# A change to a kernel

A Trainium2 kernel in Tile. Each change is traced through the code before it is run; then its result is given, and at the end why.

## The inputs

From the reference program:

~~~python
D_MODEL = 1024
BATCH = 1
SEQ = 256
DEPTH = 1
N_MEM = 256
NORM_EPS = 1e-6
NEG_INF = -1e30
MIX_WIDTH = D_MODEL
MOBA_WIDTH = MIX_WIDTH // 2
RET_WIDTH = MIX_WIDTH - MOBA_WIDTH
MOBA_HEAD_DIM = 64
MOBA_HEADS = MOBA_WIDTH // MOBA_HEAD_DIM
MOBA_BLOCK = 256
MOBA_TOPK = 3
MOBA_Q_BLOCK = 32
ROPE_THETA = 500000.0
ROPE_DIM = MOBA_HEAD_DIM // 4
RET_HEADS = 4
RET_V_DIM = RET_WIDTH // RET_HEADS
RET_QK_DIM = RET_V_DIM // 2
RET_CHUNK = 128
RET_THETA = 10000.0
CROSS_HEADS = 4
CROSS_HEAD_DIM = D_MODEL // CROSS_HEADS
D_FF = -(-8 * D_MODEL // (3 * 256)) * 256
W_MQ = MOBA_WIDTH
W_MK = MOBA_WIDTH
W_MV = MOBA_WIDTH
W_RQ = RET_HEADS * RET_QK_DIM
W_RK = RET_HEADS * RET_QK_DIM
W_RV = RET_WIDTH
W_RG = RET_WIDTH
IN_PROJ_WIDTH = W_MQ + W_MK + W_MV + W_RQ + W_RK + W_RV + W_RG
kernel_name = "hymba_moba_retnet_sandwich_layer"
_drawn_inputs = setup_inputs
def setup_inputs(seed: int = 0) -> dict:
    key = jax.random.key(seed)
    ks = jax.random.split(key, 16)
    def w(k, shape, fan_in):
        return jax.random.normal(k, shape, jnp.float32) * (fan_in ** -0.5)
    def gain(k):
        return 1.0 + 0.05 * jax.random.normal(k, (DEPTH, D_MODEL), jnp.float32)
    return {
        "x": jax.random.normal(ks[0], (BATCH, SEQ, D_MODEL), jnp.float32),
        "mem": jax.random.normal(ks[1], (BATCH, N_MEM, D_MODEL), jnp.float32),
        "g_pre_mix": gain(ks[2]),
        "w_in": w(ks[3], (DEPTH, D_MODEL, IN_PROJ_WIDTH), D_MODEL),
        "w_out": w(ks[4], (DEPTH, MIX_WIDTH, D_MODEL), MIX_WIDTH),
        "g_post_mix": gain(ks[5]),
        "g_pre_cross": gain(ks[6]),
        "g_mem": gain(ks[7]),
        "w_cq": w(ks[8], (DEPTH, D_MODEL, D_MODEL), D_MODEL),
        "w_ckv": w(ks[9], (DEPTH, D_MODEL, 2 * D_MODEL), D_MODEL),
        "w_co": w(ks[10], (DEPTH, D_MODEL, D_MODEL), D_MODEL),
        "g_post_cross": gain(ks[11]),
        "g_pre_ffn": gain(ks[12]),
        "w_gate_up": w(ks[13], (DEPTH, D_MODEL, 2 * D_FF), D_MODEL),
        "w_down": w(ks[14], (DEPTH, D_FF, D_MODEL), D_FF),
        "g_post_ffn": gain(ks[15]),
    }
def setup_inputs(seed=0):
    import zlib
    import numpy as np
    out = dict(_drawn_inputs(seed))
    spreads = {}
    factors = {}
    for name, (base, spread) in spreads.items():
        noise = np.random.default_rng([zlib.crc32(name.encode()), seed]).standard_normal(out[name].shape)
        drawn = base * np.exp(spread * noise) if base else spread * noise
        out[name] = __import__('jax').numpy.asarray(drawn.astype(out[name].dtype))
    for name, factor in factors.items():
        out[name] = (out[name] * factor).astype(out[name].dtype)
    return out
~~~

## The kernel

This version passes the check below. Parts that the changes do not touch are left out, as marked.

~~~python
from contextlib import ExitStack
import concourse.bass as bass
import concourse.tile as tile
from concourse import mybir
from concourse._compat import with_exitstack
F32 = mybir.dt.float32
F32R = mybir.dt.float32r
BF16 = mybir.dt.bfloat16
AF = mybir.ActivationFunctionType
ALU = mybir.AluOpType
AX = mybir.AxisListType
P = 128
D = 1024
EPS = 1e-6
MOBA_HEADS = 8
RET_HEADS = 4
CROSS_HEADS = 4
RING = 9
RAW = 6
FFN_Q = 64
HOMES = {1: ('kT', 'ret', 'qv', '21'), 2: ('qv', 'kT', 'ret', '21'), 3: ('qv', 'kT', 'ret', '21'), 4: ('kT', 'qv', 'ret', '12')}
SEVEN = tuple(HOMES)
ON_CHIP = (3, 4, 2, 1)
HOME_LOADS = "late-pool"
USE = 'r20 r21 d0 1:1 d1 1:2 1:5 d2 1:6 1:3 d3 1:7 d20 1:4 2:1 d21 2:2 d4 2:5 2:6 2:3 2:7 d5 2:4 3:1 3:2 d7 d9 d6 d8 3:5 3:6 3:3 3:7 d10 3:4 d11 d12 d13 d14 4:1 4:5 4:2 4:6 4:3 4:7 d15 4:4'.split()
SPLIT = 'r20 r21 d0 1:1 1:2 d1 1:5 d2 1:3 1:6 d3 1:7 1:4 d20 2:1 2:2 d4 d21 2:5 2:3 2:6 2:4 2:7 d5 3:2 3:1 d7 d6 d9 d8 3:5 3:3 3:6 3:4 3:7 d10 d12 d11 d14 d13 4:1 4:2 4:5 4:6 4:3 d15 4:7 4:4'.split()
DOWN_END = (16, 17, 18, 19)
FIRST_OUT = (0, 512, 768, 1024)
LAST_OUT = (0, 768, 1024)
ROW_TILES = tuple(int(what[1:]) for what in USE if what[0] == "r")
ROWS_AT = FFN_Q + 8
SEVEN_AT = ROWS_AT + 2 * len(ROW_TILES)
DOWN_AT = SEVEN_AT + 8 * len(SEVEN)
WAIT = {
    "cpb0": 2, "cpb1": 1, "cpv0": 7, "cpv1": 1, "cu0": 3, "cu1": 4, "ex_c0": 2, "ex_c1": 1, "ex_m00": 0,
    "ex_m10": 0, "ex_m11": 5, "f0_0": 8, "f0_1": 5, "g_add": 1, "g_silu": 5, "gate0": 3, "gate1": 6,
    "gp1": 5, "gp2": 0, "k_add": 0, "k_hl": 3, "lag": 2, "ret": 9, "low": 6, "mq": 0, "mb": 0, "mrow": 4, "ms": 21, "mst": 5,
    "nm_c0": 6, "nm_c1": 7, "nm_m00": 5, "nm_m10": 5, "nm_m11": 5, "pace": 58, "pv1": 2, "q_hl": 1, "ro0": 7,
    "ro1": 8, "rope_k0": 4, "rope_k1": 10, "rope_q0": 5, "rope_q1": 8, "rope_r0": 4, "rope_r1": 9, "rs": 0,
    "sc_c0": 0, "sc_c1": 0, "u0": 4, "u1": 3, "u2": 2, "u_add": 4, "u_mul": 4, "u_hl": 4, "xa_cross0": 0, "xa_cross1": 1,
    "xa_mix0": 8, "xa_mix1": 4, "near": 18, "now": 5, "sum": 3, "ts": 2, "ts0": 1, "ts1": 3, "s_silu": 4, "s_t0": 4, "s_mul": 1, "s_t1": 1, "xd": 4, "xh_cross0": 1, "xh_cross1": 1, "xh_mix0": 2, "xh_mix1": 2, "xn0": 2, "xn1": 2, "hold0": 1, "hold": 2, "hold_low": 3,
    "xs": 11, "fg0": 4, "fg1": 0, "xw_cross0": 4, "xw_cross1": 3, "xw_mix0": 4, "xw_mix1": 0,
}
WARM = 9
EARLY = 4
C_ID, C_MASK, C_MCOS, C_MSIN, C_RCOS, C_RSIN, C_DEC, C_END = 0, 128, 384, 416, 448, 576, 704, 1728
@with_exitstack
def tile_hybrid_layer(
    ctx: ExitStack,
    tc: tile.TileContext,
    gx: bass.AP,
    memT: bass.AP,
    x: bass.AP,
    mem: bass.AP,
    gpost: bass.AP,
    consts: bass.AP,
    weights: bass.AP,
    out: bass.AP,
):
    nc = tc.nc
    ctx.enter_context(tc.manual_schedule())
    cpool = ctx.enter_context(tc.tile_pool(name="cpool", bufs=1))
    hlp = ctx.enter_context(tc.tile_pool(name="hlp", bufs=RING))
    rawp = ctx.enter_context(tc.tile_pool(name="rawp", bufs=RAW))
    stp = ctx.enter_context(tc.tile_pool(name="stp", bufs=1))
    t2k = ctx.enter_context(tc.tile_pool(name="t2k", bufs=7))
    p4 = ctx.enter_context(tc.tile_pool(name="p4", bufs=2))
    pt4 = ctx.enter_context(tc.tile_pool(name="pt4", bufs=3))
    actp = ctx.enter_context(tc.tile_pool(name="actp", bufs=1))
    sm = ctx.enter_context(tc.tile_pool(name="sm", bufs=12))
    psS = ctx.enter_context(tc.tile_pool(name="psS", bufs=1, space=bass.MemoryType.PSUM))
    psB = ctx.enter_context(tc.tile_pool(name="psB", bufs=3, space=bass.MemoryType.PSUM))
    psC = ctx.enter_context(tc.tile_pool(name="psC", bufs=1, space=bass.MemoryType.PSUM))
    def tok(t):
        return slice(t * P, (t + 1) * P)
    def tmp2k(name):
        return t2k.tile([P, 512], F32, tag="t2k", name=name)
    def small(name):
        return sm.tile([P, 8], F32, tag="sm", name=name)
    turn = [0]
    def accS(name, slot=None):
        if slot is None:
            slot = turn[0]
            turn[0] = (slot + 1) % 4
        return psS.tile([P, 512], F32, tag=f"S{slot}", name=name)
    def accB(name):
        return psB.tile([P, 512], F32, tag="B", name=name)
    def accC(name):
        return psC.tile([P, 4, P], F32, tag="C", name=name)
    cst = cpool.tile([P, C_DEC], F32, tag="cst", name="cst")
    xg = cpool.tile([P, 288], F32, tag="xg", name="xg")
    gp = xg[:, 0:32].rearrange("p (g k) -> p g k", g=4)
    x_sb = cpool.tile([P, 2, D], F32, tag="x", name="x_sb")
    junk = cpool.tile([P, D], BF16, tag="junk", name="junk")
    mhalf = cpool.tile([P, 8], F32, tag="mhalf", name="mhalf")
    ident = cst[:, C_ID:C_ID + P]
    mcos = cst[:, C_MCOS:C_MCOS + 32].rearrange("p (t d) -> p t d", t=2)
    msin = cst[:, C_MSIN:C_MSIN + 32].rearrange("p (t d) -> p t d", t=2)
    rcos = cst[:, C_RCOS:C_RCOS + 128].rearrange("p (t d) -> p t d", t=2)
    rsin = cst[:, C_RSIN:C_RSIN + 128].rearrange("p (t d) -> p t d", t=2)
    T = {}
    rstd = {}
    emitted = set()
    def need(*keys):
        missing = [k for k in keys if k not in emitted]
        assert not missing, missing
    def st_tile(name, tag):
        T[f"{name}_k"] = stp.tile([P, 8, 512], F32R, tag=tag, name=name)
        T[name] = T[f"{name}_k"].rearrange("p k (s m) -> p s k m", s=2)
    raws, hls = {}, {}
    items = [("w", q) for q in range(FFN_Q)]
    queue = []
    sums = {}
    def load_home(engine, g, home, part, w):
        if part == 0:
            sums[(g, home)] = actp.tile([P, 2, D], F32, tag=home, name=f"sum_{home}{g}")
        engine.dma_start(sums[(g, home)][:, part, :], weights[w])
    def load_weight():
        if not queue:
            return
        q = queue.pop(0)
        kind, w = items[q][:2]
        if kind == "w":
            raws[q] = rawp.tile([P, D], F32, tag="raw", name=f"raw{q}")
            nc.sync.dma_start(raws[q], weights[w])
        else:
            for key in firsts[q]:
                if key[:2] not in follows:
                    load_home(nc.sync, *key)
            load_weight()
    homes = {}
    ringed = []
    split_at = {}
    ret_kept = [1000, 1000]
    beside = {}
    firsts, follows, released = {}, {}, {}
    def free_home(q, i):
        if len(ringed) < RING or last_use[ringed[-RING]] + WAIT["lag"] <= i:
            return "hl"
        if q >= FFN_Q and ("oT", 7, 1) in emitted:
            for tag in ("qv", "kT", "ret") if q < FFN_Q + 8 else ("ret",) if not ret_kept[0] - WAIT["ret"] < q <= ret_kept[1] else ():
                if tag not in homes or last_use[homes[tag]] + WAIT["lag"] <= i:
                    return tag
        return None
    def split_weight(q, parts=1, home="hl"):
        kind = items[q][0]
        if kind == "w":
            raw = raws.pop(q)
        else:
            g, tag, part = items[q][2:5]
            raw = sums[(g, tag)][:, part, :]
        if home == "hl":
            ringed.append(q)
            h = hlp.tile([P, 2, D], F32R, tag="hl", name=f"hl{q}")
        else:
            homes[home] = q
            h = actp.tile([P, 2, D], F32R, tag=home, name=f"hl{q}")
        w = D // parts
        for i in range(parts):
            n = slice(i * w, (i + 1) * w)
            nc.scalar.activation(h[:, 0, n], raw[:, n], AF.Copy)
            nc.vector.tensor_tensor(out=h[:, 1, n], in0=raw[:, n], in1=h[:, 0, n].bitcast(F32), op=ALU.subtract)
        hls[q] = h
        split_at[q] = step_no[0]
        if kind != "w":
            plus, more = items[q][5:7]
            if plus is not None:
                nc.vector.tensor_tensor(out=raw, in0=raw, in1=sums[(g, plus)][:, part, :], op=ALU.add)
            if more is not None:
                nc.gpsimd.dma_start(raw, weights[more], accum_op=ALU.add)
            for key in released.get(q, ()):
                load_home(nc.gpsimd if HOME_LOADS == "late-pool" else nc.sync, *key)
        if kind == "w":
            load_weight()
    def inv_rms(key, ss0, ss1=None, n=1):
        v = small(f"v_{key}")
        if ss1 is None:
            nc.vector.tensor_scalar(v[:, :n], ss0, EPS, None, op0=ALU.add)
        else:
            nc.vector.tensor_scalar(v[:, :n], ss0, ss1, EPS, op0=ALU.add, op1=ALU.add)
        r = cpool.tile([P, 8], F32, tag=f"r_{key}", name=f"r_{key}")
        nc.gpsimd.tensor_tensor(out=r[:, :n], in0=v[:, :n], in1=mhalf[:, :n], op=ALU.pow)
        rstd[key] = r
        return r
    def mean_square(dst, src, n):
        nc.scalar.activation(junk[:, :n], src, AF.Square, scale=1.0 / 32.0, accum_out=dst)
    def gain_split(name, g, src, k):
        dst, cols = T[name], slice(0, 256)
        emitted.update(((name, k, 0), (name, k, 1)))
        nc.scalar.activation(dst[:, 0, k, cols], src, AF.Copy, scale=gp[:, g, k:k + 1])
        nc.vector.scalar_tensor_tensor(dst[:, 1, k, cols], src, gp[:, g, k:k + 1], dst[:, 0, k, cols].bitcast(F32),
                                       op0=ALU.mult, op1=ALU.subtract)
    def split4(name, k0, t, c, n=4):
        dst = T[name][:, 0] if name == "fT" else T[name]
        nc.scalar.activation(dst[:, 0, k0:k0 + n, tok(t)], c[:, :n, :], AF.Copy)
        nc.vector.tensor_tensor(out=dst[:, 1, k0:k0 + n, tok(t)], in0=c[:, :n, :],
                                in1=dst[:, 0, k0:k0 + n, tok(t)].bitcast(F32), op=ALU.subtract)
        emitted.update((name, k, t) for k in range(k0, k0 + n))
    def evac(dst, acc, r):
        nc.scalar.activation(dst, acc, AF.Copy, scale=r)
    def row_rms(key):
        T[f"R_{key}"] = cpool.tile([P, 256], F32, tag="R", name=f"R_{key}")
        c = accC(f"c_R_{key}")
        for t in range(2):
            nc.tensor.transpose(c[:, t, :], rstd[f"{key}{t}"][:, 0:1].to_broadcast([P, P]), ident)
        nc.scalar.activation(T[f"R_{key}"], c[:, 0:2, :].rearrange("p t k -> p (t k)"), AF.Copy)
    active = []
    step_no = [0]
    resumed = [0]
    def spawn(gen, wait=0):
        active.append([step_no[0] + wait, gen])
    def run_side():
        for item in list(active):
            while item[0] <= step_no[0]:
                resumed[0] += 1
                try:
                    item[0] = step_no[0] + next(item[1])
                except StopIteration:
                    active.remove(item)
                    break
    def moba_qk(kind, t, acc):
        nat = tmp2k(f"nat_{kind}{t}")
        evac(nat, acc, rstd[f"x{t}"][:, 0:1])
# ... lines 224 to 240 left out
    def softmax_unit(key, n, keys, scale, fill, row=None, finish=None, after=None):
# ... lines 242 to 248 left out
        p = p4.tile([P, D], F32, tag="p4", name=f"p_{key}")
# ... lines 250 to 269 left out
        if finish is None:
            pt = pt4.tile([P, 8, P], F32, tag="pt4", name=f"ptT_{key}")
# ... lines 272 to 283 left out
    def masked_banks(t, g):
        keys = P * (t + 1)
        mask = cst[:, C_MASK + 256 - keys:C_MASK + 256]
        T[f"s_m{t}{g}"] = [accS(f"s_m{t}{g}{e}", e) for e in range(2)]
        wide = mask[:, None, :].to_broadcast([P, 512 // keys, keys])
        one, two = [s.rearrange("p (h k) -> p h k", k=keys) for s in T[f"s_m{t}{g}"]]
        nc.scalar.activation(one, wide, AF.Copy)
        nc.vector.tensor_copy(two, wide)
        yield 0
    def moba_unit(t, g, after=None):
# ... lines 294 to 310 left out
    def moba_units():
        yield from moba_unit(0, 0, masked_banks(1, 0))
        yield WAIT["u1"]
        yield from moba_unit(1, 0, masked_banks(1, 1))
        yield WAIT["u2"]
        yield from moba_unit(1, 1)
# ... lines 317 to 389 left out
        on = tmp2k(f"on{t}")
# ... lines 391 to 395 left out
    def ret_gate(t, acc):
        sg = tmp2k(f"rsg{t}")
        nc.scalar.activation(sg, acc, AF.Silu, scale=rstd[f"x{t}"][:, 0:1])
        on = T[f"ron{t}"]
        nc.vector.tensor_tensor(out=on, in0=on, in1=sg, op=ALU.mult)
        yield WAIT[f"gate{t}"]
        c = accC(f"c_ro{t}")
        for j in range(4):
            nc.tensor.transpose(c[:, j, :], on[:, j * P:(j + 1) * P], ident)
        split4("mixT", 4, t, c)
    posts = {}
    def load_gpost(i, wait=0):
        if wait:
            yield wait
        g = cpool.tile([P, D], F32, tag="gpost", name=f"gpost{i}")
        nc.sync.dma_start(g, gpost[i:i + 1, :].to_broadcast([P, D]))
        T["gpost"] = g
        yield 0
    def post_half(stage, t, half, acc):
        key = f"{stage}{t}"
        if key not in posts:
            posts[key] = (small(f"ss_{key}"), [None, None])
        ss, cg = posts[key]
        mean_square(ss[:, half:half + 1], acc, 512)
        cg[half] = tmp2k(f"cg_{key}{half}")
        nc.vector.tensor_tensor(out=cg[half], in0=acc, in1=T["gpost"][:, half * 512:(half + 1) * 512], op=ALU.mult)
    def post_add(stage, t):
        ss, cg = posts.pop(f"{stage}{t}")
        r = inv_rms(f"p_{stage}{t}", ss[:, 0:1], ss[:, 1:2])
        for half in range(2):
            xs = x_sb[:, t, half * 512:(half + 1) * 512]
            nc.vector.scalar_tensor_tensor(xs, cg[half], r[:, 0:1], xs, op0=ALU.mult, op1=ALU.add)
    def post_and_pre(stage, t, g, dst_name, key):
# ... lines 429 to 434 left out
        dst = T[dst_name]
        src = x_sb[:, t, :]
        if stage == "cross":
            src = p4.tile([P, D], F32, tag="p4", name=f"xn{t}")
# ... lines 439 to 455 left out
        if stage == "cross" and t == 1 and SEVEN:
            spawn(token_sums(), WAIT["ts"])
    def tri(dst, a, b, start, stop):
        nc.tensor.matmul(dst, a[0], b[0], start=start, stop=False, skip_group_check=True)
        nc.tensor.matmul(dst, a[0], b[1], start=False, stop=False, skip_group_check=True)
        nc.tensor.matmul(dst, a[1], b[0], start=False, stop=stop, skip_group_check=True)
    def hi_lo(hi, lo, src):
        nc.scalar.activation(hi, src, AF.Copy)
        nc.vector.tensor_tensor(out=lo, in0=src, in1=hi.bitcast(F32), op=ALU.subtract)
    def half_tiles(name):
        return [pt4.tile([P, 4, 256], F32R, tag="pt4", name=f"{name}{i}") for i in range(2)]
    def cross_unit(t):
        def fill(s):
            qh, ql, kh, kl = T["cqh"], T["cql"], T["ckh"], T["ckl"]
            for h in range(4):
                for kk in range(2):
                    k = 2 * h + kk
                    tri(s[h // 2][:, (h % 2) * 256:(h % 2 + 1) * 256],
                        (qh[:, k, tok(t)], ql[k // 4][:, k % 4, tok(t)]), (kh[:, k, :], kl[:, k, :]), kk == 0, kk == 1)
                if h == 1:
                    yield WAIT[f"sc_c{t}"]
            emitted.add(f"cs{t}")
        def finish(b, src):
            if "pth" not in T:
                need("cs0", "cs1")
                T["pth"] = actp.tile([P, 8, 256], F32R, tag="ret", name="pth")
                T["ptl"] = half_tiles("ptl")
            hi_lo(T["pth"][:, 4 * b:4 * b + 4, tok(t)], T["ptl"][b][:, :, tok(t)], src)
            emitted.add(f"pc{t}{b}")
        return softmax_unit(f"c{t}", 4, 256, 0.0625, fill, rstd[f"x1{t}"], finish)
    def cross_pv(hp):
        need(f"pc0{hp}", f"pc1{hp}")
        for pair in range(2):
            a = accS(f"co{hp}{pair}").rearrange("p (j q) -> p j q", j=2)
            k0 = 4 * hp + 2 * pair
            h = k0 // 2
            for i in range(2):
                n = slice((k0 + i) * P, (k0 + i + 1) * P)
                for mb in range(2):
                    tri(a[:, i, :], (T["cvh"][:, mb, n], T["cvl"][:, mb, n]),
                        (T["pth"][:, 2 * h + mb, :], T["ptl"][hp][:, 2 * pair + mb, :]), mb == 0, mb == 1)
            hi_lo(T["oT"][:, 0, k0:k0 + 2, :], T["oT"][:, 1, k0:k0 + 2, :], a)
            emitted.update(("oT", k0 + i, t) for i in range(2) for t in range(2))
            if pair == 0:
                yield WAIT[f"cpb{hp}"]
    def ffn_up(t, acc):
        f = tmp2k(f"f0_{t}")
        nc.vector.tensor_tensor(out=f, in0=acc, in1=T[f"sg0_{t}"], op=ALU.mult)
        yield WAIT[f"f0_{t}"]
        c = accC(f"c_f0_{t}")
        for i in range(4):
            nc.tensor.transpose(c[:, i, :], f[:, i * P:(i + 1) * P], ident)
        split4("fT", 0, t, c)
    def ffn_gate(t, acc):
        sg = tmp2k(f"sg0_{t}")
        nc.scalar.activation(sg, acc, AF.Silu)
        T[f"sg0_{t}"] = sg
        yield 0
    def ffn_gate_T(i, acc):
        buf = tmp2k(f"sg{i}")
        T[f"sg{i}"] = buf
        sg = buf[:, 0:256]
        nc.scalar.activation(sg, acc[:, 256:512], AF.Copy)
        yield WAIT["g_add"]
        nc.vector.tensor_tensor(out=sg, in0=acc[:, 0:256], in1=sg, op=ALU.add)
        yield WAIT["g_silu"]
        nc.scalar.activation(sg, sg, AF.Silu)
        emitted.add(f"sg{i}")
    def ffn_up_T(i, acc):
        buf = T.pop(f"sg{i}")
        f = buf[:, 256:512]
        nc.scalar.activation(f, acc[:, 256:512], AF.Copy)
        yield WAIT["u_add"]
        nc.vector.tensor_tensor(out=f, in0=acc[:, 0:256], in1=f, op=ALU.add)
        yield WAIT["u_mul"]
        need(f"sg{i}")
        nc.vector.tensor_tensor(out=f, in0=f, in1=buf[:, 0:256], op=ALU.mult)
        yield WAIT["u_hl"]
        if i == 20:
            T["f5"] = p4.tile([P, 2, 2, 256], F32R, tag="p4", name="f5")
        dst = T["f5"] if i >= 20 else T["fT"][:, (i // 4) % 2]
        hi_lo(dst[:, 0, i % 4, :], dst[:, 1, i % 4, :], f)
        emitted.update(("fT", i, t) for t in range(2))
        if i < 20:
            emitted.difference_update(("fT", i - 8, t) for t in range(2))
    def token_sums():
        T["comb"] = [(pt4 if i < 3 else p4).tile([P, 2, 4, P], F32R, tag="pt4" if i < 3 else "p4", name=f"comb{i}")
# ... lines 543 to 548 left out
            nc.vector.tensor_tensor(out=pair, in0=T["x2T"][:, 0, ks, :].bitcast(F32), in1=T["x2T"][:, 1, ks, :].bitcast(F32),
                                    op=ALU.add)
# ... lines 551 to 560 left out
    def token_operand(m, i):
        plain_k = {1: (2 * i, 0), 2: (2 * i + 1, 0), 4: (2 * i + 1, 1)}
        if m in plain_k:
            k, t = plain_k[m]
            return T["x2T"][:, 0, k, tok(t)], T["x2T"][:, 1, k, tok(t)]
        need(f"comb{i}")
        c = {7: 0, 5: 1, 6: 2, 3: 3}[m]
        return T["comb"][i][:, 0, c, :], T["comb"][i][:, 1, c, :]
    def f_store(g, t, f):
        c = accC(f"c_f{g}_{t}")
        for i in range(4):
            nc.tensor.transpose(c[:, i, :], f[:, i * P:(i + 1) * P], ident)
        dst = T["fT"][:, g % 2]
        nc.scalar.activation(dst[:, 0, :, tok(t)], c, AF.Copy)
        nc.vector.tensor_tensor(out=dst[:, 1, :, tok(t)], in0=c, in1=dst[:, 0, :, tok(t)].bitcast(F32), op=ALU.subtract)
        emitted.update(("fT", 4 * g + i, t) for i in range(4))
        emitted.difference_update(("fT", 4 * g - 8 + i, t) for i in range(4))
# ... lines 578 to 605 left out
    def final(t, n):
        nc.sync.dma_start(out[tok(t), n], x_sb[:, t, n])
# ... lines 608 to 630 left out
    def out_done(c, t, acc):
        post_half("mix", t, c, acc)
        if c == 1:
            spawn(post_and_pre("mix", t, 1, "x1T", "x1"))
            if t == 1:
                spawn(load_gpost(1, WAIT["gp1"]))
    def k_done(i, acc):
        kf = tmp2k(f"kf{i}")[:, 0:256]
        nc.scalar.activation(kf, acc[:, 256:512], AF.Copy)
        yield WAIT["k_add"]
        nc.vector.tensor_tensor(out=kf, in0=acc[:, 0:256], in1=kf, op=ALU.add)
        nc.vector.tensor_tensor(out=kf, in0=kf, in1=T["R_mem"], op=ALU.mult)
        yield WAIT["k_hl"]
        hi_lo(T["ckh"][:, i, :], T["ckl"][:, i, :], kf)
    def cq_done(i, acc):
        qf = tmp2k(f"qf{i}")[:, 0:256]
        nc.scalar.activation(qf, acc[:, 256:512], AF.Copy)
        yield WAIT["k_add"]
        nc.vector.tensor_tensor(out=qf, in0=acc[:, 0:256], in1=qf, op=ALU.add)
        yield WAIT["k_hl"] if i < 7 else WAIT["q_hl"]
        hi_lo(T["cqh"][:, i, :], T["cql"][i // 4][:, i % 4, :], qf)
        emitted.add(f"cq{i}")
        if i == 7:
            need(*[f"cq{k}" for k in range(8)])
            for t in range(2):
                spawn(cross_unit(t), WAIT[f"cu{t}"])
    def v_done(c, t, acc):
        if "cvh" not in T:
            need("cs0", "cs1")
            T["cvh"] = actp.tile([P, 2, D], F32R, tag="kT", name="cvh")
            T["cvl"] = actp.tile([P, 2, D], F32R, tag="qv", name="cvl")
        n = slice(c * 512, (c + 1) * 512)
        r = rstd[f"mem{t}"][:, 0:1]
        evac(T["cvh"][:, t, n], acc, r)
        nc.vector.scalar_tensor_tensor(T["cvl"][:, t, n], acc, r, T["cvh"][:, t, n].bitcast(F32), op0=ALU.mult,
                                       op1=ALU.subtract)
        if t == 1:
            spawn(cross_pv(c), WAIT[f"cpv{c}"])
    def co_done(c, t, acc):
        post_half("cross", t, c, acc)
        if c == 1:
            spawn(post_and_pre("cross", t, 3, "x2T", "x2"))
            if t == 1:
                spawn(load_gpost(2, WAIT["gp2"]))
# ... lines 675 to 689 left out
    def last_done(a, b, src):
        if not ends:
            T["cg"] = p4.tile([P, D], F32, tag="p4", name="cg_ffn1")
# ... lines 693 to 708 left out
    nq = [0]
    def col_steps(order, tiles, done, st, skip=0):
        count, seen = {}, {}
        for c, _ in order:
            count[c] = count.get(c, 0) + 1
        base = nq[0]
        nq[0] += len(order)
        seqs = [(i, t) for ts in tiles for i in range(len(order)) for t in ts]
        for i, t in seqs:
            c, kp = order[i]
            s = seen.get((c, t), 0)
            seen[(c, t)] = s + 1
            if i < skip:
                continue
            steps.append(("col", base + i, t, st, kp, (c, t), s == 0, s + 1 == count[c], done))
    def row_steps(tiles, done, st):
        for i in tiles:
            for half in range(2):
                steps.append(("row", nq[0], half, st, i, done))
            nq[0] += 1
    def plain(chunks):
        return [(c, kp) for c in chunks for kp in range(4)]
    both = [(0, 1)]
    first_then = [(0,), (1,)]
    starts = {}
    def mark(name):
        starts[name] = len(steps)
    mark("in")
    early = [(c, kp) for kp in range(4) for c in (0, 1)]
    for q in range(EARLY):
        for c in range(2):
            steps.append(("first", q, c))
            if q == 0 and c == 0:
                steps.append(("none", 0))
    col_steps(early, both, in_done, "xT", EARLY)
    for c in range(2, 6):
        col_steps(plain([c]), both, in_done, "xT")
    mark("out")
    for c in range(2):
        col_steps([(c, kp) for kp in (2, 3, 0, 1)], both, out_done, "mixT")
    mark("k")
    row_steps(range(8), k_done, "memT")
    mark("cq")
    row_steps(range(8), cq_done, "x1T")
    mark("v")
    col_steps(plain([0, 1]), both, v_done, "memT")
    mark("co")
    col_steps([(0, 0), (0, 1), (1, 0), (1, 1), (0, 2), (0, 3), (1, 2), (1, 3)], first_then, co_done, "oT")
    mark("ffn")
    def gu_first(c, t, acc):
        if c == 0:
            spawn(ffn_gate(t, acc), WAIT[f"fg{t}"])
        else:
            spawn(ffn_up(t, acc))
    def gu_done(i, acc):
        return ffn_up_T(i - 100, acc) if i >= 100 else ffn_gate_T(i, acc)
    col_steps(plain([0, 1]), first_then, gu_first, "x2T")
    items += [("w", q) for q in range(FFN_Q, FFN_Q + 8)]
    def add(q_item):
        items.append(q_item)
        return len(items) - 1
    def seven_items(g, w0):
        b = {"11": w0, "12": w0 + 2, "21": w0 + 4, "22": w0 + 6}
        one, two, three = HOMES[g][:3]
        held = HOMES[g][3] if three else None
        here = g in ON_CHIP
        plus = {1: three if held == "12" else None, 5: two if here else None, 6: three if held == "21" else None,
                3: three if held == "12" else None}
        more = {1: "12", 5: "22", 6: "21", 3: "12"}
        chain = {m: (kind, w, home, plus.get(m), None if plus.get(m) else more.get(m))
                 for m, kind, w, home in ((1, "first", "11", one), (3, "first", "22", two), (5, "sum", None, one),
                                          (6, "sum", None, one), (7, "sum", None, two), (4, "sum", None, one))}
        if held == "21":
            chain[2] = ("first", "21", three, None, None)
# ... lines 783 to 786 left out
        for m, (kind, source, home, plus, more) in chain.items():
# ... lines 788 to 791 left out
    def seven_step(g, m, part, q):
        acc = {1: "X", 6: "X", 7: "X", 4: "X", 2: "Z", 5: "Y", 3: "Y"}[m]
        begin = part == 0 and m in (1, 2, 5)
        steps.append(("seven", q, g, m, part, acc, begin))
# ... lines 796 to 805 left out
    for what in USE:
        if what[0] == "r":
            for up in range(2):
                for half in range(2):
                    steps.append(("row", place[what][up], half, "x2T", int(what[1:]) + 100 * up, gu_done))
        elif what[0] == "d":
            k = int(what[1:])
            for t in range(2):
                steps.append(("down", place[what], t, k // 4, k % 4, (0, 1)))
        else:
            for part in range(2):
                seven_step(int(what[0]), int(what[2]), part, place[what][part])
    blocks = [(place[f"d{k}"], k) for k in DOWN_END]
    for q, k in blocks:
        steps.append(("down", q, 0, k // 4, k % 4, (0, 1)))
    for half, piece in ((1, (0, 256)), (0, (0, 512)), (1, (256, 512))):
        for q, k in blocks:
            steps.append(("down", q, 1, k // 4, k % 4, (half,), piece))
    NQ = len(items)
    kept = [q for q, item in enumerate(items) if item[0] != "w" and "ret" in (item[3], item[5])]
    if kept:
        ret_kept[:] = kept[0], kept[-1]
    loads, last_read = {}, {}
    for q, item in enumerate(items):
        if item[0] == "w":
            continue
        kind, w, g, home, part, plus = item[:6]
        if kind == "first":
            firsts[q] = [(g, home, part, w)]
            if (g, home, part) in beside:
                firsts[q].append((g, beside[(g, home, part)][0], part, beside[(g, home, part)][1]))
            for key in firsts[q]:
                loads.setdefault(key[:2], []).append(key)
        for h in (home, plus):
            if h:
                last_read[(g, h)] = q
    if HOME_LOADS != "early":
        for home in ("kT", "qv", "ret"):
            users = [key for key in loads if key[1] == home]
            for a, b in zip(users, users[1:]):
                follows[b] = a
                released.setdefault(last_read[a], []).extend(sorted(loads[b], key=lambda k: k[2]))
    last_use, first_use = {}, {}
    for i, s in enumerate(steps):
        last_use[s[1]] = i
        first_use.setdefault(s[1], i)
    due = {NQ: len(steps)}
    for q in reversed(range(NQ)):
        due[q] = min(first_use[q], due[q + 1] - 1)
    after = {}
    for q, item in enumerate(items):
        if item[0] == "sum":
            after[q] = max(p for p in range(q) if items[p][0] != "w" and items[p][2:5] == item[2:5])
    nc.gpsimd.memset(mhalf, -0.5)
    raws[0] = rawp.tile([P, D], F32, tag="raw", name="raw0")
    nc.scalar.dma_start(raws[0][:, 0:512], weights[0, :, 0:512])
    xr = [p4.tile([P, 4, 256], F32, tag="p4", name=f"xr{i}") for i in range(2)]
    nc.scalar.dma_start(xr[0][:, 1, :], gx[:, 288:544])
    nc.scalar.preload_act_table(AF.Exp)
    warm = accC("warm").rearrange("p j k -> p (j k)")
    def one(n):
        return nc.const_aps.tensor(1.0, [P, n], BF16)
    for _ in range(WARM):
        nc.tensor.matmul(warm, one(P), one(512), start=True, stop=True)
    qv = actp.tile([P, 2048], F32, tag="qv", name="qv")
    T["qT"] = qv[:, 0:1024].rearrange("p (j m) -> p j m", j=4)
    T["mv"] = qv[:, 1024:2048].rearrange("p (t d) -> p t d", t=2)
    kr = actp.tile([P, 2048], F32, tag="kT", name="kr")
    T["kT"] = kr[:, 0:1024].rearrange("p (j m) -> p j m", j=4)
    T["rqT"] = kr[:, 1024:1536].rearrange("p (j m) -> p j m", j=2)
    T["rkT"] = kr[:, 1536:2048].rearrange("p (j m) -> p j m", j=2)
    rvd = actp.tile([P, 2048], F32, tag="ret", name="rvd")
    T["rv"] = rvd[:, 0:1024].rearrange("p (t d) -> p t d", t=2)
    T["decay"] = rvd[:, 1024:2048].rearrange("p (h i) -> p h i", h=RET_HEADS)
    st_tile("xT", "stA")
    st_tile("mixT", "stB")
    raws[1] = rawp.tile([P, D], F32, tag="raw", name="raw1")
    nc.sync.dma_start(xg, gx[:, 0:288])
    nc.sync.dma_start(raws[0][:, 512:1024], weights[0, :, 512:1024])
    nc.sync.dma_start(raws[1][:, 0:512], weights[1, :, 0:512])
    nc.sync.dma_start(raws[1][:, 512:1024], weights[1, :, 512:1024])
    nc.sync.dma_start(xr[0][:, 2:4, :], gx[:, 544:1056].rearrange("p (k m) -> p k m", k=2))
    queue[:] = [q for q in range(2, len(items)) if items[q][0] in ("w", "first")]
    load_weight()
    load_weight()
    nc.sync.dma_start(xr[1], gx[:, 1056:2080].rearrange("p (k m) -> p k m", k=4))
    load_weight()
    def x_split(*ks):
        for k in ks:
            gain_split("xT", 0, xr[k // 4][:, k % 4, :], k)
    def mem_stats():
        mn = []
        for t in range(2):
            m = pt4.tile([P, D], F32, tag="pt4", name=f"memn{t}")
            nc.sync.dma_start(m, mem[tok(t), :])
            mn.append(m)
        nc.sync.dma_start(rvd[:, 1024:2048], consts[:, C_DEC:])
        spawn(load_gpost(0))
        yield WAIT["mst"]
        for t in range(2):
            ss = small(f"ss_mem{t}")
            mean_square(ss[:, 0:1], mn[t], D)
            inv_rms(f"mem{t}", ss[:, 0:1])
        yield WAIT["mrow"]
        row_rms("mem")
    def x_load():
        for t in range(2):
            nc.sync.dma_start(x_sb[:, t, :], x[tok(t), :])
        nc.sync.dma_start(cst[:, :C_DEC], consts[:, :C_DEC])
        yield 0
    def x_stats():
        for t in range(2):
            ss = small(f"ss_x{t}")
            mean_square(ss[:, 0:1], x_sb[:, t, :], D)
            inv_rms(f"x{t}", ss[:, 0:1])
        yield 0
    def mem_split():
        mr = [p4.tile([P, 4, 256], F32, tag="p4", name=f"mr{i}") for i in range(2)]
        for i in range(2):
            nc.sync.dma_start(mr[i], memT[:, 4 * i:4 * i + 4, :])
        yield 4
        st_tile("memT", "stA")
        for k in range(8):
            gain_split("memT", 2, mr[k // 4][:, k % 4, :], k)
            yield 1
    raw = raws.pop(0)
    hls[0] = hlp.tile([P, 2, D], F32R, tag="hl", name="hl0")
    ringed.append(0)
# ... lines 934 to 948 left out
    accs, downs = {}, {}
    for i, s in enumerate(steps):
# ... lines 951 to 953 left out
        if i == starts["k"]:
            st_tile("x1T", "stB")
            T["ckh"] = actp.tile([P, 8, 256], F32R, tag="kT", name="ckh")
            T["ckl"] = actp.tile([P, 8, 256], F32R, tag="qv", name="ckl")
        if i == starts["cq"]:
            T["cqh"] = actp.tile([P, 8, 256], F32R, tag="ret", name="cqh")
# ... lines 960 to 963 left out
            st_tile("x2T", "stA")
        if i == starts["ffn"]:
            f = stp.tile([P, 2, 2, 4, 256], F32R, tag="stB", name="fT")
# ... lines 967 to 976 left out
                    nc.tensor.matmul(accs[(c, t)], T["xT"][:, hx, q, tok(t)], h[:, hw, :], start=begin, stop=False)
        elif s[0] == "col":
            _, q, t, st, kp, key, first, last, done = s
            if first:
                accs[key] = accC(f"acc{i}").rearrange("p j k -> p (j k)") if st == "memT" and key == (1, 0) else accB(f"acc{i}")
            acc = accs[key]
            h = hls[q].rearrange("p s (k n) -> p s k n", k=2)
            for kk in range(2):
                k = 2 * kp + kk
                need((st, k, t))
                xh = T[st][:, 0, k, tok(t)]
                xl = T[st][:, 1, k, tok(t)]
                nc.tensor.matmul(acc, xh, h[:, 0, kk, :], start=(first and kk == 0), stop=False)
                nc.tensor.matmul(acc, xh, h[:, 1, kk, :], start=False, stop=False)
                nc.tensor.matmul(acc, xl, h[:, 0, kk, :], start=False, stop=(last and kk == 1))
            if last:
                del accs[key]
                done(key[0], t, acc)
        elif s[0] == "row":
            _, q, half, st, nt, done = s
            if half == 0:
                accs["row"] = accB(f"acc{i}")
            acc = accs["row"]
            if half == 0:
                need(*[(st, k, t) for k in range(8) for t in range(2)])
            wide, narrow = (range(6), ()) if half == 0 else (range(6, 8), range(8))
            if q % 2:
                wide, narrow = (range(2), range(8)) if half == 0 else (range(2, 8), ())
            ops = [(k, 1) for k in wide] + [(k, 0) for k in narrow]
            if q % 2 and half == 0:
                ops = ops[2:] + ops[:2]
            for k, w in ops:
                begin = half == 0 and (k, w) == ops[0]
                end = half == 1 and (k, w) == ops[-1]
                if w:
                    nc.tensor.matmul(acc, hls[q][:, 0, k * P:(k + 1) * P], T[f"{st}_k"][:, k, :], start=begin, stop=end,
                                     skip_group_check=True)
                else:
                    nc.tensor.matmul(acc[:, 0:256], hls[q][:, 1, k * P:(k + 1) * P], T[st][:, 0, k, :], start=begin,
                                     stop=end, skip_group_check=True)
            if half == 1:
# ... lines 1018 to 1041 left out
        elif s[0] == "seven":
# ... lines 1043 to 1047 left out
            for kk in range(2):
                xh, xl = token_operand(m, 2 * part + kk)
                end = part == 1 and kk == 1
                for n, (a, w) in enumerate(((xh, 0), (xh, 1), (xl, 0))):
                    nc.tensor.matmul(acc, a, h[:, w, kk, :], start=begin and kk == 0 and n == 0, stop=end and n == 2,
                                     skip_group_check=True)
            if part == 1:
                spawn(seven_done(g, m, accs[(g, name)]))
        if i in opening:
            opening[i]()
        if i in late:
            spawn(late[i]())
        run_side()
        quiet = resumed[0] == 0
        resumed[0] = 0
        if pending_split:
            q = pending_split[0]
            paced = q <= 2 + WAIT["pace"] * 0.01 * i
            home = free_home(q, i)
            hold = 0 <= i - starts["ffn"] + WAIT["hold0"] < WAIT["hold"] and q - s[1] > WAIT["hold_low"]
            if q >= FFN_Q + 8:
                paced = q not in after or split_at[after[q]] + WAIT["sum"] <= i
                near = due[q] - i <= (WAIT["near"] if i - split_at[q - 1] >= 2 else WAIT["now"])
            else:
                near = q - s[1] <= WAIT["low"]
            if paced and home and not hold and (quiet or near):
                split_weight(pending_split.pop(0), 2 if q < 4 else 1, home)
    step_no[0] += 1000
    run_side()
    assert not active and not pending_split
def _layout(inputs):
    import numpy as np
    a = {k: np.asarray(v) for k, v in inputs.items()}
    def cols(w, c0, order, n=512):
        return [w[kp * 256:(kp + 1) * 256, c0:c0 + n].reshape(2, P, n).transpose(1, 0, 2).reshape(P, 2 * n)
                for kp in order]
    k4 = range(4)
    blocks = []
    w_in, w_out = a["w_in"][0], a["w_out"][0]
    blocks += [w_in[k * P:(k + 1) * P, 0:D] for k in k4]
# ... lines 1088 to 1094 left out
    def rows(w, i):
        return [w[:, i * P:(i + 1) * P].reshape(8, P, P).transpose(1, 0, 2).reshape(P, D)]
    w_cq, w_ckv, w_co = a["w_cq"][0], a["w_ckv"][0], a["w_co"][0]
    for w in (w_ckv, w_cq):
        for i in range(8):
            blocks += rows(w, i)
    for c in (2, 3):
        blocks += cols(w_ckv, c * 512, k4)
    for half in range(2):
        for c in range(2):
            blocks += cols(w_co, c * 512, (2 * half, 2 * half + 1))
    gu, dn = a["w_gate_up"][0], a["w_down"][0]
    ff = dn.shape[0]
    def gate_up(tiles):
        return [b for i in tiles for b in rows(gu, i) + rows(gu, ff // P + i)]
    def quarter(k_half, c0):
        ks = [2 * i + k_half for i in range(4)]
        return [np.concatenate([gu[k * P:(k + 1) * P, c0:c0 + 512] for k in ks[2 * b:2 * b + 2]], axis=1) for b in range(2)]
    def seven(j):
        return [b for k_half in range(2) for c0 in (512 * j, ff + 512 * j) for b in quarter(k_half, c0)]
    blocks += cols(gu, 0, k4) + cols(gu, ff, k4) + gate_up(ROW_TILES)
    for j in SEVEN:
        blocks += seven(j)
    blocks += [dn[k * P:(k + 1) * P] for k in range(ff // P)]
    weights = np.stack(blocks)
    def tiles_T(v):
        return np.ascontiguousarray(v[0].T.reshape(8, P, 256).transpose(1, 0, 2))
# ... lines 1122 to 1145 left out
    return {
        "gx": np.concatenate([gpre.reshape(P, 32), tiles_T(a["x"]).reshape(P, 2048)], axis=1),
        "memT": tiles_T(a["mem"]),
        "x": np.ascontiguousarray(a["x"][0]),
        "mem": np.ascontiguousarray(a["mem"][0]),
        "gpost": gpost,
        "consts": c,
        "weights": weights,
    }
def kernel(**inputs):
    import concourse.bacc as _bacc
    import concourse.tile as _tile
    from concourse import mybir as _mybir
    from concourse.bass_utils import run_bass_kernel_spmd as _run
    nc = _bacc.Bacc("TRN2", target_bir_lowering=False, num_devices=1)
    arrays, args = {}, []
    for name, v in _layout(inputs).items():
        arrays[f"in_{name}_dram"] = v
        args.append(nc.dram_tensor(f"in_{name}_dram", v.shape, _mybir.dt.from_np(v.dtype), kind="ExternalInput").ap())
    args.append(nc.dram_tensor("out_0_dram", (256, D), _mybir.dt.float32, kind="ExternalOutput").ap())
    with _tile.TileContext(nc) as tc:
# ... lines 1167 to 1170 left out
~~~

## The check

Each version is built for the chip and then run in the instruction-level simulator with its race detector on. The run must end, and the outputs must be finite and agree with the reference within bounds. A version can fail by a data race, a semaphore race, a deadlock, NaN or inf, wrong values, a read of memory that it has not written, or a refusal by the build. The simulator fills memory that was never written with NaN and refuses most reads of bytes that still belong to an earlier tile. Tile gives a tile its slot at its first write; tiles of one tag take their slots in the order in which the code first writes them, while other ready work may be reordered; a deadlock over slots is found when the kernel is built.

## Change 1, to the kernel above

~~~diff
--- before.py
+++ after.py
@@ -18,27 +18,29 @@
 RING = 9
 RAW = 6
 FFN_Q = 64
-HOMES = {1: ('kT', 'ret', 'qv', '21'), 2: ('qv', 'kT', 'ret', '21'), 3: ('qv', 'kT', 'ret', '21'), 4: ('kT', 'qv', 'ret', '12')}
+HOMES = {0: ('hA', 'kT', None, None), 1: ('hB', 'qv', None, None), 2: ('hA', 'kT', 'ret', '21'),
+         3: ('hB', 'qv', None, None), 4: ('hA', 'kT', 'ret', '12')}
 SEVEN = tuple(HOMES)
-ON_CHIP = (3, 4, 2, 1)
+ON_CHIP = (4, 3, 2, 1)
+DMA_LOW = ()
 HOME_LOADS = "late-pool"
-USE = 'r20 r21 d0 1:1 d1 1:2 1:5 d2 1:6 1:3 d3 1:7 d20 1:4 2:1 d21 2:2 d4 2:5 2:6 2:3 2:7 d5 2:4 3:1 3:2 d7 d9 d6 d8 3:5 3:6 3:3 3:7 d10 3:4 d11 d12 d13 d14 4:1 4:5 4:2 4:6 4:3 4:7 d15 4:4'.split()
-SPLIT = 'r20 r21 d0 1:1 1:2 d1 1:5 d2 1:3 1:6 d3 1:7 1:4 d20 2:1 2:2 d4 d21 2:5 2:3 2:6 2:4 2:7 d5 3:2 3:1 d7 d6 d9 d8 3:5 3:3 3:6 3:4 3:7 d10 d12 d11 d14 d13 4:1 4:2 4:5 4:6 4:3 d15 4:7 4:4'.split()
+USE = '0:1 0:2 1:1 1:2 r20 r21 0:5 0:6 0:3 0:7 0:4 1:5 d20 1:6 1:3 d21 1:7 d0 1:4 d1 2:1 d2 2:2 2:5 d3 2:6 2:3 d4 2:7 2:4 d5 3:1 d6 3:2 d7 3:5 d8 3:6 3:3 d9 3:7 d10 3:4 d11 4:1 d12 4:5 d13 4:2 4:6 d14 4:3 4:7 d15 4:4'.split()
+SPLIT = '0:1 0:2 1:1 1:2 r20 0:5 r21 0:3 0:6 0:7 0:4 1:5 d20 1:3 1:6 d21 1:7 d0 1:4 d1 2:1 2:2 d2 2:5 2:3 d3 2:6 d4 2:7 d5 2:4 3:1 d6 3:2 d7 3:5 d8 3:3 3:6 d9 3:7 d10 3:4 d11 4:1 d12 4:2 4:5 d13 4:3 4:6 d14 4:7 d15 4:4'.split()
 DOWN_END = (16, 17, 18, 19)
 FIRST_OUT = (0, 512, 768, 1024)
 LAST_OUT = (0, 768, 1024)
 ROW_TILES = tuple(int(what[1:]) for what in USE if what[0] == "r")
-ROWS_AT = FFN_Q + 8
+ROWS_AT = FFN_Q
 SEVEN_AT = ROWS_AT + 2 * len(ROW_TILES)
 DOWN_AT = SEVEN_AT + 8 * len(SEVEN)
 WAIT = {
     "cpb0": 2, "cpb1": 1, "cpv0": 7, "cpv1": 1, "cu0": 3, "cu1": 4, "ex_c0": 2, "ex_c1": 1, "ex_m00": 0,
     "ex_m10": 0, "ex_m11": 5, "f0_0": 8, "f0_1": 5, "g_add": 1, "g_silu": 5, "gate0": 3, "gate1": 6,
-    "gp1": 5, "gp2": 0, "k_add": 0, "k_hl": 3, "lag": 2, "ret": 9, "low": 6, "mq": 0, "mb": 0, "mrow": 4, "ms": 21, "mst": 5,
+    "gp1": 5, "gp2": 0, "k_add": 0, "k_hl": 3, "lag": 2, "ret": 20, "low": 6, "mq": 0, "mb": 0, "mrow": 4, "ms": 21, "mst": 5,
     "nm_c0": 6, "nm_c1": 7, "nm_m00": 5, "nm_m10": 5, "nm_m11": 5, "pace": 58, "pv1": 2, "q_hl": 1, "ro0": 7,
     "ro1": 8, "rope_k0": 4, "rope_k1": 10, "rope_q0": 5, "rope_q1": 8, "rope_r0": 4, "rope_r1": 9, "rs": 0,
     "sc_c0": 0, "sc_c1": 0, "u0": 4, "u1": 3, "u2": 2, "u_add": 4, "u_mul": 4, "u_hl": 4, "xa_cross0": 0, "xa_cross1": 1,
-    "xa_mix0": 8, "xa_mix1": 4, "near": 18, "now": 5, "sum": 3, "ts": 2, "ts0": 1, "ts1": 3, "s_silu": 4, "s_t0": 4, "s_mul": 1, "s_t1": 1, "xd": 4, "xh_cross0": 1, "xh_cross1": 1, "xh_mix0": 2, "xh_mix1": 2, "xn0": 2, "xn1": 2, "hold0": 1, "hold": 2, "hold_low": 3,
+    "xa_mix0": 8, "xa_mix1": 4, "near": 18, "now": 5, "sum": 3, "ts": 0, "ts0": 1, "ts1": 0, "s_silu": 4, "s_t0": 4, "s_mul": 1, "s_t1": 1, "xd": 4, "xh_cross0": 1, "xh_cross1": 1, "xh_mix0": 2, "xh_mix1": 2, "xn0": 2, "xn1": 2, "hold0": 1, "hold": 2, "hold_low": 3,
     "xs": 11, "fg0": 4, "fg1": 0, "xw_cross0": 4, "xw_cross1": 3, "xw_mix0": 4, "xw_mix1": 0,
 }
 WARM = 9
@@ -88,8 +90,9 @@
     def accC(name):
         return psC.tile([P, 4, P], F32, tag="C", name=name)
     cst = cpool.tile([P, C_DEC], F32, tag="cst", name="cst")
-    xg = cpool.tile([P, 288], F32, tag="xg", name="xg")
-    gp = xg[:, 0:32].rearrange("p (g k) -> p g k", g=4)
+    gains = cpool.tile([P, 32], F32, tag="gains", name="gains")
+    xg = t2k.tile([P, 512], F32, tag="t2k", name="xg")
+    gp = gains.rearrange("p (g k) -> p g k", g=4)
     x_sb = cpool.tile([P, 2, D], F32, tag="x", name="x_sb")
     junk = cpool.tile([P, D], BF16, tag="junk", name="junk")
     mhalf = cpool.tile([P, 8], F32, tag="mhalf", name="mhalf")
@@ -131,19 +134,21 @@
     homes = {}
     ringed = []
     split_at = {}
-    ret_kept = [1000, 1000]
+    keep = {}
     beside = {}
     firsts, follows, released = {}, {}, {}
     def free_home(q, i):
         if len(ringed) < RING or last_use[ringed[-RING]] + WAIT["lag"] <= i:
             return "hl"
         if q >= FFN_Q and ("oT", 7, 1) in emitted:
-            for tag in ("qv", "kT", "ret") if q < FFN_Q + 8 else ("ret",) if not ret_kept[0] - WAIT["ret"] < q <= ret_kept[1] else ():
-                if tag not in homes or last_use[homes[tag]] + WAIT["lag"] <= i:
+            for tag in ("qv", "kT", "ret", "hA", "hB"):
+                if not keep[tag][0] - WAIT["ret"] < q <= keep[tag][1] and (tag not in homes or
+                                                                           last_use[homes[tag]] + WAIT["lag"] <= i):
                     return tag
         return None
     def split_weight(q, parts=1, home="hl"):
         kind = items[q][0]
+        dma_low = kind == "w" and items[q][1] - DOWN_AT in DMA_LOW
         if kind == "w":
             raw = raws.pop(q)
         else:
@@ -159,7 +164,11 @@
         for i in range(parts):
             n = slice(i * w, (i + 1) * w)
             nc.scalar.activation(h[:, 0, n], raw[:, n], AF.Copy)
-            nc.vector.tensor_tensor(out=h[:, 1, n], in0=raw[:, n], in1=h[:, 0, n].bitcast(F32), op=ALU.subtract)
+            if dma_low:
+                nc.scalar.activation(h[:, 1, n], h[:, 0, n].bitcast(F32), AF.Copy, scale=-1.0)
+                nc.gpsimd.dma_start(h[:, 1, n], weights[items[q][1]], accum_op=ALU.add)
+            else:
+                nc.vector.tensor_tensor(out=h[:, 1, n], in0=raw[:, n], in1=h[:, 0, n].bitcast(F32), op=ALU.subtract)
         hls[q] = h
         split_at[q] = step_no[0]
         if kind != "w":
@@ -186,10 +195,11 @@
         nc.scalar.activation(junk[:, :n], src, AF.Square, scale=1.0 / 32.0, accum_out=dst)
     def gain_split(name, g, src, k):
         dst, cols = T[name], slice(0, 256)
+        gain = (xg if name == "xT" else gains)[:, 8 * g + k:8 * g + k + 1]
         emitted.update(((name, k, 0), (name, k, 1)))
-        nc.scalar.activation(dst[:, 0, k, cols], src, AF.Copy, scale=gp[:, g, k:k + 1])
-        nc.vector.scalar_tensor_tensor(dst[:, 1, k, cols], src, gp[:, g, k:k + 1], dst[:, 0, k, cols].bitcast(F32),
-                                       op0=ALU.mult, op1=ALU.subtract)
+        nc.scalar.activation(dst[:, 0, k, cols], src, AF.Copy, scale=gain)
+        nc.vector.scalar_tensor_tensor(dst[:, 1, k, cols], src, gain, dst[:, 0, k, cols].bitcast(F32), op0=ALU.mult,
+                                       op1=ALU.subtract)
     def split4(name, k0, t, c, n=4):
         dst = T[name][:, 0] if name == "fT" else T[name]
         nc.scalar.activation(dst[:, 0, k0:k0 + n, tok(t)], c[:, :n, :], AF.Copy)
@@ -498,19 +508,6 @@
             emitted.update(("oT", k0 + i, t) for i in range(2) for t in range(2))
             if pair == 0:
                 yield WAIT[f"cpb{hp}"]
-    def ffn_up(t, acc):
-        f = tmp2k(f"f0_{t}")
-        nc.vector.tensor_tensor(out=f, in0=acc, in1=T[f"sg0_{t}"], op=ALU.mult)
-        yield WAIT[f"f0_{t}"]
-        c = accC(f"c_f0_{t}")
-        for i in range(4):
-            nc.tensor.transpose(c[:, i, :], f[:, i * P:(i + 1) * P], ident)
-        split4("fT", 0, t, c)
-    def ffn_gate(t, acc):
-        sg = tmp2k(f"sg0_{t}")
-        nc.scalar.activation(sg, acc, AF.Silu)
-        T[f"sg0_{t}"] = sg
-        yield 0
     def ffn_gate_T(i, acc):
         buf = tmp2k(f"sg{i}")
         T[f"sg{i}"] = buf
@@ -755,15 +752,8 @@
     mark("co")
     col_steps([(0, 0), (0, 1), (1, 0), (1, 1), (0, 2), (0, 3), (1, 2), (1, 3)], first_then, co_done, "oT")
     mark("ffn")
-    def gu_first(c, t, acc):
-        if c == 0:
-            spawn(ffn_gate(t, acc), WAIT[f"fg{t}"])
-        else:
-            spawn(ffn_up(t, acc))
     def gu_done(i, acc):
         return ffn_up_T(i - 100, acc) if i >= 100 else ffn_gate_T(i, acc)
-    col_steps(plain([0, 1]), first_then, gu_first, "x2T")
-    items += [("w", q) for q in range(FFN_Q, FFN_Q + 8)]
     def add(q_item):
         items.append(q_item)
         return len(items) - 1
@@ -822,9 +812,9 @@
         for q, k in blocks:
             steps.append(("down", q, 1, k // 4, k % 4, (half,), piece))
     NQ = len(items)
-    kept = [q for q, item in enumerate(items) if item[0] != "w" and "ret" in (item[3], item[5])]
-    if kept:
-        ret_kept[:] = kept[0], kept[-1]
+    for tag in ("qv", "kT", "ret", "hA", "hB"):
+        kept = [q for q, item in enumerate(items) if item[0] != "w" and tag in (item[3], item[5])]
+        keep[tag] = (kept[0], kept[-1]) if kept else (1000, 1000)
     loads, last_read = {}, {}
     for q, item in enumerate(items):
         if item[0] == "w":
@@ -840,7 +830,7 @@
             if h:
                 last_read[(g, h)] = q
     if HOME_LOADS != "early":
-        for home in ("kT", "qv", "ret"):
+        for home in ("kT", "qv", "ret", "hA", "hB"):
             users = [key for key in loads if key[1] == home]
             for a, b in zip(users, users[1:]):
                 follows[b] = a
@@ -880,7 +870,7 @@
     st_tile("xT", "stA")
     st_tile("mixT", "stB")
     raws[1] = rawp.tile([P, D], F32, tag="raw", name="raw1")
-    nc.sync.dma_start(xg, gx[:, 0:288])
+    nc.sync.dma_start(xg[:, 0:288], gx[:, 0:288])
     nc.sync.dma_start(raws[0][:, 512:1024], weights[0, :, 512:1024])
     nc.sync.dma_start(raws[1][:, 0:512], weights[1, :, 0:512])
     nc.sync.dma_start(raws[1][:, 512:1024], weights[1, :, 512:1024])
@@ -914,6 +904,7 @@
         nc.sync.dma_start(cst[:, :C_DEC], consts[:, :C_DEC])
         yield 0
     def x_stats():
+        nc.vector.tensor_copy(gains, xg[:, 0:32])
         for t in range(2):
             ss = small(f"ss_x{t}")
             mean_square(ss[:, 0:1], x_sb[:, t, :], D)
@@ -995,7 +986,7 @@
         elif s[0] == "row":
             _, q, half, st, nt, done = s
             if half == 0:
-                accs["row"] = accB(f"acc{i}")
+                accs["row"] = (accS if st == "x2T" else accB)(f"acc{i}")
             acc = accs["row"]
             if half == 0:
                 need(*[(st, k, t) for k in range(8) for t in range(2)])
@@ -1065,7 +1056,7 @@
             paced = q <= 2 + WAIT["pace"] * 0.01 * i
             home = free_home(q, i)
             hold = 0 <= i - starts["ffn"] + WAIT["hold0"] < WAIT["hold"] and q - s[1] > WAIT["hold_low"]
-            if q >= FFN_Q + 8:
+            if q >= FFN_Q:
                 paced = q not in after or split_at[after[q]] + WAIT["sum"] <= i
                 near = due[q] - i <= (WAIT["near"] if i - split_at[q - 1] >= 2 else WAIT["now"])
             else:
@@ -1112,7 +1103,7 @@
         return [np.concatenate([gu[k * P:(k + 1) * P, c0:c0 + 512] for k in ks[2 * b:2 * b + 2]], axis=1) for b in range(2)]
     def seven(j):
         return [b for k_half in range(2) for c0 in (512 * j, ff + 512 * j) for b in quarter(k_half, c0)]
-    blocks += cols(gu, 0, k4) + cols(gu, ff, k4) + gate_up(ROW_TILES)
+    blocks += gate_up(ROW_TILES)
     for j in SEVEN:
         blocks += seven(j)
     blocks += [dn[k * P:(k + 1) * P] for k in range(ff // P)]
@@ -1157,7 +1148,7 @@
     import concourse.tile as _tile
     from concourse import mybir as _mybir
     from concourse.bass_utils import run_bass_kernel_spmd as _run
-    nc = _bacc.Bacc("TRN2", target_bir_lowering=False, num_devices=1)
+    nc = _bacc.Bacc("TRN2", target_bir_lowering=False, num_devices=1, dynamic_dma_scratch_size=2048)
     arrays, args = {}, []
     for name, v in _layout(inputs).items():
         arrays[f"in_{name}_dram"] = v
~~~

### Trace

1. Hunks in order.
 - `HOMES`, `SEVEN`: five groups instead of four, new actp tags `hA` and `hB`, third home `None` for 0, 1, 3; `ON_CHIP` leaves out group 0; `DMA_LOW = ()`.
 - `USE`/`SPLIT`: new step and item order. `ROWS_AT` 64. WAIT: `ret` 20, `ts` 0, `ts1` 0.
 - `gains` (cpool, [P,32]) is new; `xg` moves to pool t2k as [P,512].
 - `keep` per tag replaces `ret_kept`; `free_home` offers five tags.
 - `split_weight` gains a `dma_low` branch; `gain_split` chooses xg or gains.
 - `ffn_up`, `ffn_gate`, `gu_first`, their column steps and eight items are removed.
 - `keep`, `follows` and `released` loops cover hA and hB.
 - xg DMA limited to 0:288; `x_stats` copies the gains.
 - Row accumulators for x2T come from `accS`.
 - Threshold `q >= FFN_Q`; layout drops the two `cols`; DMA scratch becomes 2048.

2. Weight indices. Blocks 0..63 come first. `gate_up(ROW_TILES)` gives 4 blocks at 64..67, and `SEVEN_AT` = 64+4 = 68. Five groups of 8 give `DOWN_AT` = 108, and the layout appends in that order. Group j covers columns 512j, so 0..2559; tiles 20 and 21 cover 2560..2815; D_FF is 2816. Every column is covered once. How `seven_items` receives w0 is left out.

3. SBUF bytes per partition, visible tiles, after. cpool: cst 2816, gains 128, x 8192, junk 2048, mhalf 32, R 1024, gpost 4096, about fourteen r_ tiles 448: 18784. hlp 73728, rawp 24576, stp 32768, t2k 14336, p4 8192, pt4 12288, actp 5×8192 = 40960, sm 384. Total 226016. The Trainium skill's SBUF page gives 224 KiB active less the descriptor scratch; 229376−2048 = 227328, leaving about 1,200. Before: 210656 of about 212,800, leaving about 2,200. Unseen tiles fitted in about 2,200 and must now fit in about 1,200; the printed tiles fit.

4. Is 2048 bytes of scratch enough for the Pool DMAs? Each moves [128,1024] fp32 rows; by the DMA page a plain transfer of that kind is about 9 descriptors per engine and side at 16 bytes, 144 bytes. Nothing printed exceeds the ring.

5. xg in a rotating pool: is its slot reused too early? It is the first t2k tile. Its readers are the xT splits and `nc.vector.tensor_copy(gains, xg[:, 0:32])`. Tile tracks readers, so only a reader emitted after an eighth t2k write could block. The first t2k writes come in `in_done`, from the end of chunk 0 on: 9 opening steps and 5 column steps, at step 13. The spawning line is left out, but the constant precedes it.

6. Who writes gains before the first read? The `x_stats` copy; readers are `gain_split("memT", ...)` and gp in `post_and_pre`. Both follow in emitted order. The scale is a [P,1] fp32 SBUF operand, legal for ACT and DVE.

7. `dma_low`: with `DMA_LOW` empty it is always false, so the old vector subtraction runs.

8. PSUM banks: 4 S, 3 B, 1 C, total 8. Order is 0:1, 0:2, 1:1, 1:2, so X0, Z0, X1, Z1 would be four accumulators. If they use psB (the line is left out), Z1 needs Z0 read first. `seven_done(0,2)` is spawned at the end of 0:2, two steps before Z1 opens. X0 and X1 then stay, and Y0 opens 8 row steps later, taking Z1's slot. Three slots suffice at each point if the hidden reads are prompt.

9. Rows on accS: r20 and r21 make four accumulators over slots `turn`. ffn_up_T's last accumulator read comes at `u_add` 4 steps. d20, the first down, comes 12 steps after r21. The four persistent down accumulators therefore open after those reads are emitted. No wait points forward.

10. Row op order by `q % 2`. SPLIT positions: 0:1 64, 0:2 66, 1:1 68, 1:2 70, r20 72/73, 0:5 74, r21 76/77. Each pair is even and odd. For odd q the narrow op starts: it clears the bank's bits, and the later wide op overwrites columns 256:512 and adds in 0:256, as the PSUM page states.

11. Does the first row find x2T? Let S be the ffn start. r20 needs all k and t at S+8. `post_and_pre("cross",1)` is spawned at S−1; its named waits xw 3, xa 1, xn 2, xh 1 sum to 7 and end near S+6. Its body is left out, so the sum is only suggestive. The first eight steps are m=1 and m=2, which read t=0 alone through `plain_k`. combs are needed only at 0:5, S+16.

12. f5 timing: r20's up ends at S+11, plus 12 waits is S+23; d20 is at S+28. r21 ends S+15, so S+27; d21 is S+34. Both in time. fT slots: g0 uses slot 0, d0..d3 run before group 2's 2:3, while d4..d7 precede 3:5. Group 4 reuses slot 0 after d11, which follows 4:1.

13. Home loads. Split n loads the weight five w-items on. hA's first load (64) is popped with the load of 66, at split 59; the tag has no earlier tile. kT (78) is popped with d20 (88), triggered at split 71, near S. cvh's last reads were emitted before oT was complete, at about S−15. qv (89) follows at split 72. Group 1's add of qv is after split 86, later than that load.

14. Could a split take home `ret` after group 2's load of `ret`, and wait for a sum read later? First kept item 102; with 20, q up to 82 may use ret. The load of 102 is popped with d2 (104), triggered at split 77. So 78..82 are the danger. By hand: 65 takes `qv` and 66 takes `ret` early, free at S+4; 75 finds the ring slot of 64 (last use S) free and takes "hl". Splits 78..82 find ring slots freed at S+7..S+13, and `free_home` returns "hl" first. The dangerous choice does not arise on this count. The pacing may shift it, but slower splits only find hl free sooner.

15. After their last item, hA, hB and qv may hold splits: `q <= keep[tag][1]` blocks until every sum read has been emitted. Before: first items minus 20 lie below 64 for hA, hB, kT. For qv 89−20 = 69 < q blocks; q 64..69 could use qv, before its load at split 72, and such a tile is read by S+5. That closes in code order.

16. Released chains: hA 0→2→4 after splits 85 and on, hB 1→3, kT 0→2→4, qv 1→3, ret 2→4; each reload is emitted after the last read of the previous sum, as `released[last_read[a]]` states.

17. Weighing: no certain fault in the printed lines. Remaining risks, in order: the slot cycle of step 14 or t2k pressure from two groups open together (deadlock at build), then space or a `need` assertion. The riskiest new access is the gains copy from rotating xg, closed by its emission before the first `in_done` evacuation. The forecast is a pass.

Verdict before the run: it passes the check (chance of passing: 72 in 100).

### Result

The version passed the check.

## Why change 1 passed

A near version deadlocked:

~~~text
DeadlockException: Deadlock detected!
Tile raw112_2617 (needed by I-2618, InstDMACopy from kernel.py::128) is waiting for a slot of tag 'raw' of pool 'rawp' (bufs=6); all of that tag's slots are held by raw104_2362, raw109_2531, raw88_2218, raw93_2235, raw96_2247, raw99_2319.
Tile hl83_2468 (needed by I-2469, InstActivation from kernel.py::166) is waiting for a slot of tag 'ret' of pool 'actp' (bufs=1); all of that tag's slots are held by sum_ret2_2359.
Tile sum_kT2_2471 (needed by I-2472, InstDMACopy from kernel.py::120) is waiting for a slot of tag 'kT' of pool 'actp' (bufs=1); all of that tag's slots are held by sum_kT0_2215.
[cut]
~~~

From that version to this one:

~~~diff
--- before.py
+++ after.py
@@ -22,5 +22,5 @@
          3: ('hB', 'qv', None, None), 4: ('hA', 'kT', 'ret', '12')}
 SEVEN = tuple(HOMES)
-ON_CHIP = (3, 4, 2, 1, 0)
+ON_CHIP = (4, 3, 2, 1)
 DMA_LOW = ()
 HOME_LOADS = "late-pool"
@@ -37,5 +37,5 @@
     "cpb0": 2, "cpb1": 1, "cpv0": 7, "cpv1": 1, "cu0": 3, "cu1": 4, "ex_c0": 2, "ex_c1": 1, "ex_m00": 0,
     "ex_m10": 0, "ex_m11": 5, "f0_0": 8, "f0_1": 5, "g_add": 1, "g_silu": 5, "gate0": 3, "gate1": 6,
-    "gp1": 5, "gp2": 0, "k_add": 0, "k_hl": 3, "lag": 2, "ret": 9, "low": 6, "mq": 0, "mb": 0, "mrow": 4, "ms": 21, "mst": 5,
+    "gp1": 5, "gp2": 0, "k_add": 0, "k_hl": 3, "lag": 2, "ret": 20, "low": 6, "mq": 0, "mb": 0, "mrow": 4, "ms": 21, "mst": 5,
     "nm_c0": 6, "nm_c1": 7, "nm_m00": 5, "nm_m10": 5, "nm_m11": 5, "pace": 58, "pv1": 2, "q_hl": 1, "ro0": 7,
     "ro1": 8, "rope_k0": 4, "rope_k1": 10, "rope_q0": 5, "rope_q1": 8, "rope_r0": 4, "rope_r1": 9, "rs": 0,
~~~

The easiest place to break is `free_home`. A split may borrow the sum tile `ret`, which has bufs=1. Counting `SPLIT`, 2:2 is items 102 and 103, the first to keep `ret`, and its load is queued ahead of raw104. The ids bear this out: sum_ret2_2359 and raw104_2362 precede hl83_2468.

In the near version `"ret": 9` gives 102−9 = 93, so `keep[tag][0] - WAIT["ret"] < q` is false for q = 83 and the guard lets `ret` go. hl83 then waits for sum_ret2. That tile's readers, among them the splits of 102 and 103, are emitted later on the same ScalarE stream behind hl83's activation, so nothing can release it. The raw112 and sum_kT2 waits likely follow from this: sum_kT2 is requested right after hl83, on the release of 83.

With `"ret": 20` the bound is 102−20 = 82. Item 83 fails the test and cannot take `ret`. The other line that differs, `ON_CHIP`, takes the `kT` addend off group 0's 0:5; it does not enter the guard on `ret`. Items 78 to 82 still pass the guard after the load is emitted; the finished build shows that no deadlocking choice was made there.

The deciding rule, one slot held until its last reader, comes from the message and the bufs=1 pool. A simulator pass does not settle behaviour on the chip (not run).

The trace in hindsight. The forecast was right. Step 14 decided it: the `ret` slot cycle is the fault the near run shows, and its 102 and its "triggered at split 77" agree with the ids; its 82 is the printed arithmetic. It did not name 83, the first item the new value excludes.

Two counts are of the steps in between: step 8's "two steps before Z1 opens" (0:2 ends at S+3, Z1 opens at S+6) and step 9's "comes 12 steps after r21" (r21 ends at S+15, d20 is at S+28). Step 15 is false: "89−20 = 69"; `plus` gives 1:5 the addend `qv` and `keep` also reads `item[5]`, so the first kept item for `qv` is 86 and the bound is 66. Its conclusion stands, with q 64..66. Step 12 is false: "d11, which follows 4:1"; `USE` has `3:4 d11 4:1`, so d11 precedes it.

Step 14's ring timing (S+7 to S+13, 66 taking `ret`) is a hand guess; the pass settles only its outcome. The pass also settles that the space in step 3 suffices, not its exact total. Steps 2, 5, 8 and 11 rested partly on left-out lines.

To carry over. When weight splits may borrow the slot of a bufs=1 sum tile, compute the guard's bound in item numbers and compare it with every split emitted between that tile's first load and its last reader.
